# Order of the query projections, the readiness rule for head-pair factors, and the length of the projection tail in the attention/convolution phase

A Trainium2 kernel in Tile, reviewed for correctness before it was run.

## The reference

~~~python
import jax, jax.numpy as jnp
from jax import lax
import numpy as np
D_MODEL = 1024
BATCH = 1
SEQ = 1024
DEPTH = 2
N_HEADS = 16
N_KV_HEADS = 2
HEAD_DIM = 64
GROUP = N_HEADS // N_KV_HEADS
ROT_DIM = HEAD_DIM // 4
ROPE_THETA = 500000.0
WINDOW = 128
BLOCK = 128
CONV_CH = D_MODEL // 2
CONV_WIDTH = 31
D_FF = -(-(8 * D_MODEL) // (3 * 256)) * 256
EPS = 1e-6
Q_W = N_HEADS * HEAD_DIM
KV_W = N_KV_HEADS * HEAD_DIM
IN_W = Q_W + 2 * KV_W + 2 * CONV_CH + 2 * D_MODEL
SPLITS = tuple(int(s) for s in np.cumsum([Q_W, KV_W, KV_W, CONV_CH, CONV_CH, D_MODEL])[:])
kernel_name = "hybrid_swa_sink_conformer_gated"
def rmsnorm(x, g):
    xf = x.astype(jnp.float32)
    y = xf * lax.rsqrt(jnp.mean(xf * xf, axis=-1, keepdims=True) + EPS)
    return (y * g.astype(jnp.float32)).astype(x.dtype)
def layernorm(x, g, b):
    xf = x.astype(jnp.float32)
    mu = jnp.mean(xf, axis=-1, keepdims=True)
    var = jnp.mean(jnp.square(xf - mu), axis=-1, keepdims=True)
    y = (xf - mu) * lax.rsqrt(var + EPS)
    return (y * g.astype(jnp.float32) + b.astype(jnp.float32)).astype(x.dtype)
def rope_tables(seq):
    inv_freq = ROPE_THETA ** (-jnp.arange(0, ROT_DIM, 2, dtype=jnp.float32) / ROT_DIM)
    ang = jnp.arange(seq, dtype=jnp.float32)[:, None] * inv_freq[None, :]
    return jnp.cos(ang), jnp.sin(ang)
def partial_rope(x, cos, sin):
    half = ROT_DIM // 2
    c = cos[None, :, None, :].astype(x.dtype)
    s = sin[None, :, None, :].astype(x.dtype)
    x1, x2, xp = x[..., :half], x[..., half:ROT_DIM], x[..., ROT_DIM:]
    return jnp.concatenate([x1 * c - x2 * s, x2 * c + x1 * s, xp], axis=-1)
def sliding_window_attention(q, k, v, sinks):
    B, T = q.shape[0], q.shape[1]
    nb = T // BLOCK
    qb = q.reshape(B, nb, BLOCK, N_KV_HEADS, GROUP, HEAD_DIM)
    def band(t):
        tp = jnp.pad(t, ((0, 0), (BLOCK, 0), (0, 0), (0, 0)))
        tp = tp.reshape(B, nb + 1, BLOCK, N_KV_HEADS, HEAD_DIM)
        return jnp.concatenate([tp[:, :-1], tp[:, 1:]], axis=2)
    kb, vb = band(k), band(v)
    scale = HEAD_DIM ** -0.5
    s = jnp.einsum('bnqkgd,bnskd->bnkgqs', qb, kb,
                   preferred_element_type=jnp.float32) * scale
    qi = jnp.arange(BLOCK)[:, None]
    sj = jnp.arange(2 * BLOCK)[None, :]
    rel = qi + BLOCK - sj
    kpos = jnp.arange(nb)[:, None, None] * BLOCK - BLOCK + sj
    mask = (rel >= 0) & (rel < WINDOW) & (kpos >= 0)
    s = jnp.where(mask[None, :, None, None], s, -jnp.inf)
    sink = sinks.astype(jnp.float32).reshape(N_KV_HEADS, GROUP)[None, None, :, :, None, None]
    m = jnp.maximum(jnp.max(s, axis=-1, keepdims=True), sink)
    p = jnp.exp(s - m)
    p = p / (jnp.sum(p, axis=-1, keepdims=True) + jnp.exp(sink - m))
    o = jnp.einsum('bnkgqs,bnskd->bnqkgd', p.astype(v.dtype), vb)
    return o.reshape(B, T, N_HEADS * HEAD_DIM)
def conformer_conv(u, ug, w_dw, b_dw, ln_g, ln_b, w_pw):
    a = u * jax.nn.sigmoid(ug)
    y = lax.conv_general_dilated(
        a, w_dw[:, None, :].astype(a.dtype), window_strides=(1,),
        padding=[(CONV_WIDTH - 1, 0)],
        dimension_numbers=('NWC', 'WIO', 'NWC'),
        feature_group_count=CONV_CH) + b_dw.astype(a.dtype)
    y = layernorm(y, ln_g, ln_b)
    y = jax.nn.silu(y)
    return jnp.einsum('btc,cd->btd', y, w_pw)
def setup_inputs(seed: int = 0) -> dict:
    key = jax.random.key(seed)
    ks = jax.random.split(key, 16)
    f32 = jnp.float32
    def nrm(k, shape, scale):
        return jax.random.normal(k, shape, f32) * scale
    return {
        "x": nrm(ks[0], (BATCH, SEQ, D_MODEL), 1.0),
        "norm_mix": 1.0 + nrm(ks[1], (DEPTH, D_MODEL), 0.02),
        "w_in": nrm(ks[2], (DEPTH, D_MODEL, IN_W), D_MODEL ** -0.5),
        "q_norm": 1.0 + nrm(ks[3], (DEPTH, HEAD_DIM), 0.02),
        "k_norm": 1.0 + nrm(ks[4], (DEPTH, HEAD_DIM), 0.02),
        "sinks": nrm(ks[5], (DEPTH, N_HEADS), 0.5),
        "conv_w": nrm(ks[6], (DEPTH, CONV_WIDTH, CONV_CH), CONV_WIDTH ** -0.5),
        "conv_b": nrm(ks[7], (DEPTH, CONV_CH), 0.02),
        "conv_ln_g": 1.0 + nrm(ks[8], (DEPTH, CONV_CH), 0.02),
        "conv_ln_b": nrm(ks[9], (DEPTH, CONV_CH), 0.02),
        "w_conv_out": nrm(ks[10], (DEPTH, CONV_CH, D_MODEL), CONV_CH ** -0.5),
        "w_out": nrm(ks[11], (DEPTH, D_MODEL, D_MODEL), D_MODEL ** -0.5),
        "norm_ffn": 1.0 + nrm(ks[12], (DEPTH, D_MODEL), 0.02),
        "w_gate_up": nrm(ks[13], (DEPTH, D_MODEL, 2 * D_FF), D_MODEL ** -0.5),
        "w_down": nrm(ks[14], (DEPTH, D_FF, D_MODEL), D_FF ** -0.5),
    }
def reference(x, norm_mix, w_in, q_norm, k_norm, sinks, conv_w, conv_b, conv_ln_g,
              conv_ln_b, w_conv_out, w_out, norm_ffn, w_gate_up, w_down):
    B, T = x.shape[0], x.shape[1]
    cos, sin = rope_tables(T)
    for l in range(DEPTH):
        h = rmsnorm(x, norm_mix[l])
        proj = jnp.einsum('btd,de->bte', h, w_in[l])
        q, k, v, u, ug, ga, gb = jnp.split(proj, SPLITS, axis=-1)
        q = q.reshape(B, T, N_HEADS, HEAD_DIM)
        k = k.reshape(B, T, N_KV_HEADS, HEAD_DIM)
        v = v.reshape(B, T, N_KV_HEADS, HEAD_DIM)
        q = partial_rope(rmsnorm(q, q_norm[l]), cos, sin)
        k = partial_rope(rmsnorm(k, k_norm[l]), cos, sin)
        a_out = sliding_window_attention(q, k, v, sinks[l])
        c_out = conformer_conv(u, ug, conv_w[l], conv_b[l], conv_ln_g[l],
                               conv_ln_b[l], w_conv_out[l])
        merged = jax.nn.sigmoid(ga) * a_out + jax.nn.sigmoid(gb) * c_out
        x = x + jnp.einsum('btd,de->bte', merged, w_out[l])
        h2 = rmsnorm(x, norm_ffn[l])
        gu = jnp.einsum('btd,df->btf', h2, w_gate_up[l])
        g, up = jnp.split(gu, 2, axis=-1)
        x = x + jnp.einsum('btf,fd->btd', jax.nn.silu(g) * up, w_down[l])
    return x
_drawn_inputs = setup_inputs
def setup_inputs(seed=0):
    import zlib
    import numpy as np
    out = dict(_drawn_inputs(seed))
    spreads = {}
    factors = {'norm_mix': 4.544,
     'q_norm': 8.0,
     'k_norm': 8.0,
     'sinks': 28.707,
     'conv_b': 3.132,
     'conv_ln_g': 5.149,
     'conv_ln_b': 5.727,
     'norm_ffn': 2.893}
    for name, (base, spread) in spreads.items():
        noise = np.random.default_rng([zlib.crc32(name.encode()), seed]).standard_normal(out[name].shape)
        drawn = base * np.exp(spread * noise) if base else spread * noise
        out[name] = __import__('jax').numpy.asarray(drawn.astype(out[name].dtype))
    for name, factor in factors.items():
        out[name] = (out[name] * factor).astype(out[name].dtype)
    return out
~~~

## The kernel before

This version deadlocked:

~~~text
DeadlockException: Deadlock detected!
Tile a_2059 (needed by I-2060, InstMemset from kernel.py::418) is waiting for a slot of tag 'a' (without tag= or offset=, a tile's tag is its name) of pool 'ap' (bufs=2); all of that tag's slots are held by a_1453, a_904.
Tile wl_614 (needed by I-616, InstTensorTensor from kernel.py::119) is waiting for a slot of tag 'wl' (without tag= or offset=, a tile's tag is its name) of pool 'w' (bufs=2); all of that tag's slots are held by wl_360, wl_475.
Tile rot_466 (needed by I-467, InstDMACopy from kernel.py::333) is waiting for a slot of tag 't4' of pool 't' (bufs=4); all of that tag's slots are held by k32_348, q32_463, sqh_462, v32_450.
Tile raw_702 (needed by I-703, InstDMACopy from kernel.py::110) is waiting for a slot of tag 'raw' (without tag= or offset=, a tile's tag is its name) of pool 'w' (bufs=2); all of that tag's slots are held by raw_472, raw_611.
Tile ptv_499 (needed by I-500, InstMatmult from kernel.py::398) is waiting for a slot of tag 'pT' of pool 'psm' (bufs=1); all of that tag's slots are held by ptk_491.
Tile wh_704 (needed by I-706, InstTensorCopy from kernel.py::118) is waiting for a slot of tag 'wh' (without tag= or offset=, a tile's tag is its name) of pool 'w' (bufs=3); all of that tag's slots are held by wh_359, wh_474, wh_613.
If the tiles on a line above must be live at the same time, raise bufs= for their tag or give some of them another tag.
[cut]
~~~

Parts that the change does not touch are left out, as marked.

~~~python
import heapq
import itertools
from contextlib import ExitStack
import numpy as np
import concourse.bass as bass
import concourse.tile as tile
from concourse import mybir
from concourse.masks import make_identity
from concourse._compat import with_exitstack
F32 = mybir.dt.float32
F32R = mybir.dt.float32r
U32 = mybir.dt.uint32
AF = mybir.ActivationFunctionType
ALU = mybir.AluOpType
AX = mybir.AxisListType
PSUM = bass.MemoryType.PSUM
DRAM = bass.MemoryType.DRAM
P = 128
T = 1024
D = 1024
DEPTH = 2
KD = D // P
NB = T // P
HD = 64
NH = 16
CC = 4
CW = 31
DFF = 2816
NF = DFF // P
EPS = 1e-6
NEG = -1.0e30
HALF = 512
V_GM = 0
V_GF = 8
V_GQ = 16
V_GK = 20
V_CB = 21
V_LG = 25
V_LB = 29
V_CWT = 33
V_SK = V_CWT + CC * CW
V_IN = V_SK + NH
NV = V_IN + 4 * 8
W_Q, W_K, W_V, W_U, W_UG, W_GA, W_GB = 0, 8, 9, 10, 14, 18, 26
@with_exitstack
def trunk(ctx, tc, xT, win, wcv, wout, wgu, wdn, vecs, cosT, sinT, cosQ, sinQ, outT):
    nc = tc.nc
    def pool(name, bufs=1, space=None, stack=None, side=None):
        kw = dict(name=name, bufs=bufs, reuse_waits="tile")
        if side is not None:
            kw["side"] = side
        if space is not None:
            kw["space"] = space
        if space is DRAM:
            kw.pop("reuse_waits")
        return (stack or ctx).enter_context(tc.tile_pool(**kw))
# ... lines 57 to 62 left out
    ident = cst.tile([P, P], F32, name="ident")
    make_identity(nc, ident)
    onesD = cst.tile([P, 1], F32, name="onesD")
    nc.gpsimd.memset(onesD, 1.0 / D)
    onesC = cst.tile([P, 1], F32, name="onesC")
    nc.gpsimd.memset(onesC, 1.0 / HALF)
    onesmat = cst.tile([P, P], F32, name="onesmat")
    nc.gpsimd.memset(onesmat, 1.0)
    meanmat = cst.tile([P, P], F32, name="meanmat")
    nc.gpsimd.memset(meanmat, 1.0 / HALF)
    blk1 = cst.tile([P, 2], F32, name="blk1")
# ... lines 74 to 76 left out
    mprev = cst.tile([P, P], F32, name="mprev")
# ... lines 78 to 80 left out
    mneg = cst.tile([P, P], F32, name="mneg")
# ... lines 82 to 84 left out
    mhalf = cst.tile([P, 16], F32, name="mhalf")
    nc.gpsimd.memset(mhalf, -0.5)
    vec = []
    for l in range(DEPTH):
        v = cst.tile([P, NV], F32, name=f"vec{l}")
# ... lines 90 to 94 left out
    for l in range(DEPTH):
        for j in INPROJ:
            wseq.append((win[l, j], KD * P))
        for i in range(8):
# ... lines 99 to 104 left out
    def fetch(limit=len(wseq)):
        limit = min(limit, wends[part[0]])
        while given[2] < limit and given[2] <= given[0] + AHEAD + 1:
            src, n = wseq[given[2]]
            raw = wp.tile([P, n], F32, tag="raw", bufs=WRAW, name="raw")
# ... lines 110 to 112 left out
        while given[1] < given[2] and given[1] <= given[0] + AHEAD:
            n = wseq[given[1]][1]
            raw = raws.pop(0)
            wh = wp.tile([P, n], F32R, tag="wh", bufs=WHI, name="wh")
            wl = wp.tile([P, n], F32R, tag="wl", bufs=WLO, name="wl")
# ... lines 118 to 127 left out
    def piece(src, n=HALF, eng=None):
        hi = fw.tile([P, n], F32R, tag="phi", bufs=NPC, name="phi")
        nc.scalar.copy(hi, src)
        lo = fw.tile([P, n], F32R, tag="plo", bufs=NPC, name="plo")
        (eng or nc.gpsimd).tensor_tensor(out=lo, in0=src, in1=hi.bitcast(F32), op=ALU.subtract)
        return hi, lo
    def wraw(src, n=KD * P):
        r = fw.tile([P, n], F32, tag="fraw", bufs=NRAW, name="fraw")
        nc.sync.dma_start(r, src)
        return r
    def fsum():
        return fw.tile([P, HALF], F32, tag="fs", bufs=4, name="fs")
    def stream(l):
        c0, c1 = slice(0, HALF), slice(HALF, 2 * HALF)
        sub = lambda o, a, b, op=ALU.subtract: nc.vector.tensor_tensor(out=o, in0=a, in1=b, op=op)
        for i, f in enumerate(FORD):
            g, u = wraw(wgu[l, f]), wraw(wgu[l, NF + f])
            if i < NCL:
# ... lines 146 to 163 left out
        for _, (a, ac), (b, bc) in DOWN:
            for p in range(NG):
                r = fw.tile([P, D], F32, tag="fraw", bufs=NRAW, name="fraw")
# ... lines 167 to 184 left out
    def after(n, fn):
        at(clock[0] + n, fn)
    busy = set()
    turn = [0]
    def when_free(bank, n, fn):
# ... lines 190 to 195 left out
    def tick():
        clock[0] += 1
        while events and events[0][0] <= clock[0]:
            heapq.heappop(events)[2]()
    def flush():
        while events:
            heapq.heappop(events)[2]()
    def mm3(ps, w, wc, x, first, last, ns=(0, 1)):
        wh, wl = w
        xh, xl = x
        for j, (a, b) in enumerate(((wh, xh), (wh, xl), (wl, xh))):
            for n in ns:
                sl = slice(n * HALF, (n + 1) * HALF)
                nc.tensor.matmul(ps[:, sl], a[:, wc], b[:, sl],
                                 start=first and j == 0, stop=last and j == 2)
    def pstile(wide=False):
        turn[0] = (turn[0] + 1) % 3 if wide else 0
        if wide and turn[0] == 2:
            return psm.tile([P, 4, 2 * P], F32, tag="S", bufs=1, name="ps").rearrange("p a b -> p (a b)")
        return psm.tile([P, T], F32, tag="ps", bufs=2, name="ps")
    def ps_pT(name):
        return psm.tile([P, HALF], F32, tag="pT", bufs=1, name=name)
    def ps_o(name):
        return psm.tile([P, HALF], F32, tag="po", bufs=1, name=name)
# ... lines 220 to 228 left out
    def t4(name):
        return tp.tile([P, T], F32, tag="t4", bufs=T4, name=name)
    def pair(tag_i):
        h = hlp.tile([P, T], F32R, tag="hl", bufs=16, name=f"h{tag_i}")
        l_ = hlp.tile([P, T], F32R, tag="hl", bufs=16, name=f"l{tag_i}")
# ... lines 234 to 257 left out
    def rsqrt_eps(pss, out):
        tmp = sm.tile([P, NB], F32, tag="rse", name="rse")
# ... lines 260 to 273 left out
    for l in range(DEPTH):
# ... lines 275 to 280 left out
        if l == 0:
# ... lines 282 to 288 left out
            xin = [ip.tile([P, T], F32, name=f"xi{e}") for e in range(KD)]
# ... lines 290 to 303 left out
        e64 = mp.tile([P, NB], F32, name="e64")
        R = mp.tile([P, T], F32, name="R")
        lsum = mp.tile([P, T], F32, name="lsum")
        yd = [dp.tile([P, T], F32, name=f"yd{l}_{c}") for c in range(CC)]
        zd = [dp.tile([P, T], F32, name=f"zd{l}_{c}") for c in range(CC)]
        mA = [dp.tile([P, T], F32, name=f"mA{l}_{i}") for i in range(8)]
        sB = [dp.tile([P, T], F32, name=f"sB{l}_{i}") for i in range(8)]
        qr = [dp.tile([2, 2, 8, 8, T], F32, name=f"qr{l}_{g}") for g in range(2)]
        qn = [dp.tile([2, 3 * P, T], F32, name=f"qn{l}_{g}") for g in range(2)]
        att = ExitStack()
        ap_ = pool("ap", 1, None, att)
        def norm_a():
            rtok = sm.tile([P, NB], F32, tag="rtok", name="rtok")
# ... lines 317 to 322 left out
        def tables(cos, sin):
            ts = [ap_.tile([P, T], F32, tag="A", bufs=AB, name=n) for n in ("ct", "st_")]
# ... lines 325 to 344 left out
        kh = [ap_.tile([P, T], F32R, name=f"kh{h}") for h in range(2)]
        kl = [ap_.tile([P, T], F32R, name=f"kl{h}") for h in range(2)]
        vv = ap_.tile([P, NB, 2, P], F32R, name="vv")
        def keys(ps):
# ... lines 349 to 356 left out
            f8 = sm.tile([P, 16], F32, tag="f8", name="f8")
            def norm():
                fk = sm.tile([P, 16], F32, tag="fk", name="fk")
                ssb = sm.tile([P, NB, 2], F32, tag="ssb", name="ssb")
# ... lines 361 to 412 left out
        def conv_g(c, ps):
# ... lines 414 to 416 left out
            a = ap_.tile([P, T + CW - 1], F32, tag="a", bufs=2, name="a")
# ... lines 418 to 420 left out
        def conv_taps():
            for c in range(CC):
                while c not in avals:
                    yield 0
                a = avals.pop(c)
                w0 = V_CWT + c * CW
                y = ap_.tile([P, T], F32, tag="y", bufs=YB, name="y")
# ... lines 428 to 436 left out
                        else:
                            nc.gpsimd.tensor_tensor(out=lsum, in0=lsum, in1=y, op=ALU.add)
                        nc.sync.dma_start(yd[c], y)
                    yield 1
            while True:
                yield 0
        taps = conv_taps()
        conv_done = [0]
        def tap(when):
            if next(taps):
                conv_done[0] += 1
                when += TS
            else:
                when += 0.5
            if conv_done[0] < CC * CW:
                at(when, lambda: tap(when))
            else:
                when_free('pT', LN1, ln_mean)
        def ln_mean():
            ys = {}
            def load(c):
                ys[c] = ap_.tile([P, T], F32, tag="a", bufs=2, name="y")
                nc.sync.dma_start(ys[c], yd[c])
            def mean(n):
                sl = slice(n * HALF, (n + 1) * HALF)
                pb = ps_pT("pmu")
                nc.tensor.matmul(pb, meanmat, lsum[:, sl], start=True, stop=True)
                nc.scalar.copy(lsum[:, sl], pb)
            def center(c):
                y = ys[c]
                nc.vector.tensor_tensor(out=y, in0=y, in1=lsum, op=ALU.subtract)
                sq = s2 if c == 0 else t4("sq")
                nc.scalar.activation(sq, y, AF.Square)
                nc.sync.dma_start(yd[c], y)
                if c > 0:
                    after(2, lambda: nc.vector.tensor_tensor(out=s2, in0=s2, in1=sq, op=ALU.add))
                if c < 2:
                    load(c + 2)
            def var():
                rln = sm.tile([P, NB], F32, tag="rln", name="rln")
                rsqrt_eps(tokmean(ps_o("pssl"), s2, onesC), rln)
                load(0)
                load(1)
                def spread():
                    dg = diag(rln)
                    for n in range(2):
                        when_free('pT', 1.5 + 2 * n, lambda n=n: bcast_half(ps_pT("pb"), dg, lsum, n))
                after(4, spread)
                for c in range(CC):
                    after(10 + LC[c], lambda c=c: out(c))
            def out(c):
                y = ys[c]
                nc.vector.tensor_tensor(out=y, in0=y, in1=lsum, op=ALU.mult)
                nc.scalar.activation(y, y, AF.Silu, bias=V(V_LB + c), scale=V(V_LG + c))
                nc.sync.dma_start(zd[c], y)
                if c < 2:
                    load(c + 2)
            s2 = ap_.tile([P, T], F32, tag="y", bufs=YB, name="s2")
            load(0)
            load(1)
            mean(0)
            when_free('pT', 2, lambda: mean(1))
            for c in range(CC):
                after(4 + LC[c], lambda c=c: center(c))
            when_free('po', 4 + LC[3] + 6, var)
        qready = {}
        ssq = {}
        qtab = []
        units_done = [0]
        def queries(t, ps):
            g, m = t // 4, t % 4
            gain = V(V_GQ + m)
            if t == 0:
                qtab.extend(tables(cosQ, sinQ))
            sq = t4("sqh")
            def store(*x):
                for w in range(2):
                    dst = qn[g][w, (m - 1) * P:m * P] if m else qr[g][w].rearrange("s h r t -> (s h r) t")
                    nc.sync.dma_start(dst, x[w])
            if m:
                hi, lo = (ap_.tile([P, T], F32R, tag=f"q{w}", bufs=1, name=f"q{w}") for w in "hl")
                nc.scalar.activation(hi, ps, AF.Copy, scale=gain)
                nc.scalar.activation(sq, ps, AF.Square)
                def rest():
                    nc.vector.scalar_tensor_tensor(out=lo, in0=ps, scalar=gain, in1=hi.bitcast(F32),
                                                   op0=ALU.mult, op1=ALU.subtract)
                    store(hi.bitcast(F32), lo.bitcast(F32))
                after(QL, rest)
            else:
                q32 = t4("q32")
                nc.scalar.activation(q32, ps, AF.Copy, scale=gain)
                nc.scalar.activation(sq, ps, AF.Square)
                rot = rope(q32, [(0, HD, HD), (HD, 0, HD)], qtab)
                def split():
                    rope_add(q32, rot)
                    hi = t4("q0h")
                    nc.scalar.copy(hi.bitcast(F32R), q32)
                    after(1.5, lambda: low(hi))
                def low(hi):
                    nc.vector.tensor_tensor(out=q32.bitcast(F32R), in0=q32, in1=hi, op=ALU.subtract)
                    store(hi, q32)
                after(QSP, split)
            def norm():
                pss = headnorm(sq, V(V_IN + 8 * m, 8), 8)
                if m == 0:
                    ssq[g] = sm.tile([P, NB, 8], F32, tag="ssq", bufs=2, name="ssq")
                    base = e64.unsqueeze(2).broadcast_to([P, NB, 8])
                else:
                    base = ssq[g]
                busy.add('po')
                def add():
                    nc.vector.tensor_tensor(out=ssq[g], in0=pss, in1=base, op=ALU.add)
                    busy.remove('po')
                    for i in ((), (0,), (1,), (2, 3))[m]:
                        factors(g, i)
                after(QN2, add)
            when_free('po', QN, norm)
        def factors(g, p):
            i = 4 * g + p
            if units_done[0] < 4 * (i - 1):
                after(1, lambda: factors(g, p))
                return
            fq = sm.tile([P, 16], F32, tag="fq", bufs=3, name="fq")
            nfq = sm.tile([P, 16], F32, tag="nfq", bufs=3, name="nfq")
            sr = sm.tile([P, NB, 2], F32, tag="sr", bufs=3, name="sr")
            own = ssq[g][:, :, 2 * p:2 * p + 2]
            fv = fq.rearrange("p (b h) -> p b h", h=2)
            nc.gpsimd.tensor_tensor(out=fv, in0=own, in1=mhalf.rearrange("p (b h) -> p b h", h=2), op=ALU.pow)
            qs = [ap_.tile([P, T], F32R, tag="qs", bufs=QSB, name=f"qs{h}") for h in range(2)]
            for h in range(2):
                hh = 2 * p + h
                for w in range(2):
                    q = qs[h].bitcast(F32)
                    nc.sync.dma_start(q[w * HD:w * HD + 16], qr[g][w, :, hh])
                    nc.sync.dma_start(q[w * HD + 16:(w + 1) * HD], qn[g][w, hh * 48:(hh + 1) * 48])
            def finish():
                nc.vector.tensor_scalar(out=nfq, in0=fq, scalar1=-1.0, scalar2=None, op0=ALU.mult)
                nc.vector.tensor_tensor(out=sr, in0=own, in1=fv, op=ALU.mult)
                nc.vector.tensor_tensor(
                    out=sr, in0=sr,
                    in1=V(V_SK + 2 * i, 2).unsqueeze(1).broadcast_to([P, NB, 2]), op=ALU.mult)
            after(4, finish)
            at(clock[0] + 5, lambda: qready.update({i: (fq, nfq, sr, qs)}))
        def units():
            n = units_done[0]
            if n // 4 not in qready:
                after(0.5, units)
                return
            unit_s(n // 4, n % 4)
            units_done[0] += 1
            if n < 31:
                after(SP, units)
        Av = {}
        def unit_s(i, j):
            fq, nfq, sr, qs = qready[i]
            hk = i // 4
            if j == 0:
                Av[i] = ap_.tile([P, T], F32, tag="A", bufs=AB, name="A")
            S = psm.tile([P, 4, 2 * P], F32, tag="S", bufs=1, name="S")
            for n in range(4):
                b, h = 2 * j + n // 2, n % 2
                qb = qs[h][:, b * P:(b + 1) * P]
                c0 = P if b == 0 else 0
                ks = slice(b * P - P + c0, (b + 1) * P)
                nc.tensor.matmul(S[:, n, c0:], qb, kh[hk][:, ks], start=True, stop=False)
                nc.tensor.matmul(S[:, n, c0:], qb, kl[hk][:, ks], start=False, stop=True)
            sc = ap_.tile([P, 4, P + 1], F32, tag="sc", bufs=SCB, name="sc")
            nc.gpsimd.tensor_copy(sc[:, :, P], sr[:, 2 * j:2 * j + 2].rearrange("p b h -> p (b h)"))
            f0 = 2 if j == 0 else 0
            nc.scalar.copy(sc[:, f0:, 0:P], S[:, f0:, P:])
            den = sm.tile([P, 4], F32, tag="den", bufs=3, name="den")
            def top():
                if j == 0:
                    nc.vector.tensor_tensor(out=sc[:, 0:2, 0:P], in0=S[:, 0:2, P:],
                                            in1=mneg.unsqueeze(1).broadcast_to([P, 2, P]), op=ALU.add)
                nc.vector.copy_predicated(
                    sc[:, f0:, 0:P], mprev.bitcast(U32).unsqueeze(1).broadcast_to([P, 4 - f0, P]),
                    S[:, f0:, 0:P])
                mx = sm.tile([P, 4], F32, tag="mx", name="mx")
                nc.vector.tensor_reduce(out=mx, in_=sc, axis=AX.X, op=ALU.max)
                nm = sm.tile([P, 4], F32, tag="nm", name="nm")
                nc.vector.tensor_tensor(out=nm, in0=mx, in1=nfq[:, 4 * j:4 * j + 4], op=ALU.mult)
                for n in range(4):
                    nc.scalar.activation(sc[:, n], sc[:, n], AF.Exp, bias=nm[:, n:n + 1],
                                         scale=fq[:, 4 * j + n:4 * j + n + 1], accum_out=den[:, n:n + 1])
            def norm():
                ri = sm.tile([P, 4], F32, tag="ri", name="ri")
# ... lines 624 to 629 left out
        def unit_t(i, j, sc):
# ... lines 631 to 634 left out
            ph = ap_.tile([P, 4, P], F32R, tag="ph", bufs=1, name="ph")
            nc.scalar.copy(ph, pt)
            pl = ap_.tile([P, 4, P], F32R, tag="pl", bufs=1, name="pl")
            after(0.6, lambda: masks(i, j, pt, ph, pl))
        def masks(i, j, pt, ph, pl):
# ... lines 640 to 642 left out
            for k, src in enumerate((ph, pl)):
                mo = ap_.tile([P, 4, P], F32R, tag=f"mo{k}", bufs=1, name="mo")
# ... lines 645 to 650 left out
        def unit_o(i, j, own, prv):
            hk = i // 4
            A = Av[i]
            busy.add('po')
            po = ps_o("po")
            for bi in range(2):
                b = 2 * j + bi
                terms = [(b, own[0]), (b, own[1])]
                if b > 0:
                    terms += [(b - 1, prv[0]), (b - 1, prv[1])]
                for n, (kb, pm) in enumerate(terms):
                    nc.tensor.matmul(po[:, bi * 2 * P:(bi + 1) * 2 * P], vv[:, kb, hk, :],
                                     pm[:, 2 * bi:2 * bi + 2].rearrange("p n q -> p (n q)"),
                                     start=n == 0, stop=n == len(terms) - 1)
            pov = po.rearrange("p (b h q) -> p b h q", b=2, h=2)
            sh = sm.tile([P, 2, P], F32, tag="sh", bufs=1, name="sh")
            nc.scalar.copy(sh[0:HD], pov[HD:P, :, 0, :])
            nc.scalar.copy(sh[HD:P], pov[0:HD, :, 1, :])
            av = A[:, 2 * j * P:(2 * j + 2) * P].rearrange("p (b q) -> p b q", b=2)
            def add():
                for h in range(2):
                    hs = slice(h * HD, (h + 1) * HD)
                    nc.vector.tensor_tensor(out=av[hs], in0=pov[hs, :, h, :], in1=sh[hs], op=ALU.add)
                busy.remove('po')
                done_o.add((i, j))
            after(1.2, add)
        gheld = {}
        def gate(ps):
            g = t4("g")
            nc.vector.tensor_tensor(out=g, in0=ps, in1=R, op=ALU.mult)
            nc.scalar.activation(g, g, AF.Sigmoid)
            return g
        done_o = set()
        def mul_a(i):
            if (i, 3) not in done_o:
                after(1, lambda: mul_a(i))
                return
            g = gheld.pop(i)
            nc.gpsimd.tensor_tensor(out=g, in0=g, in1=Av.pop(i), op=ALU.mult)
            nc.sync.dma_start(mA[i], g)
        wk, wv = next_w(), next_w()
        psk = pstile()
        psv = psm.tile([P, 4, 2 * P], F32, tag="S", bufs=1, name="psv").rearrange("p a b -> p (a b)")
        both = ((wk, psk), (wv, psv))
        steps = [(k, (0, 1), both) for k in range(KD)]
        if l > 0:
            steps = [(k, (0, 1), both) for k in range(4, KD)] + [(k, (0,), both) for k in range(4)]
            steps += [(k, (1,), (x,)) for x in both for k in range(4)]
        for i, (k, ns, wps) in enumerate(steps):
            for w, ps in wps:
                mm3(ps, w, slice(k * P, (k + 1) * P), xs[k], i == 0, k == steps[-1][0], ns)
            if i < 7:
                tick()
        after(0 if l else NA, norm_a)
        dve = ExitStack()
        dve.enter_context(tc.manual_schedule(engines={mybir.EngineType.DVE}))
        keys(psk)
        tick()
        def project(j):
            ps = inproj()
            if j < W_K:
                queries(j, ps)
            elif W_U <= j < W_UG:
                conv_u(j - W_U, ps)
            elif W_UG <= j < W_GA:
                conv_g(j - W_UG, ps)
            elif W_GA <= j < W_GB:
                gheld[j - W_GA] = gate(ps)
                mul_a(j - W_GA)
            else:
                nc.sync.dma_start(sB[j - W_GB], gate(ps))
        for idx, j in enumerate(INPROJ[2:-TAIL]):
            if idx == 0:
                after(NV_, lambda: values(psv))
            project(j)
            if j == W_UG:
                tap(clock[0] + 2)
            if j == W_Q + 1:
                after(S0, units)
            tick()
        while events:
            tick()
        assert conv_done[0] == CC * CW
        dve.close()
        att.close()
        zp_s = ExitStack()
        zp = pool("zp", 1, None, zp_s)
        zs = []
        for c in range(CC):
            z = zp.tile([P, T], F32, tag="z", bufs=4, name="z")
            nc.sync.dma_start(z, zd[c])
            zh = zp.tile([P, T], F32R, name=f"zh{c}")
            nc.scalar.copy(zh, z)
            zl = zp.tile([P, T], F32R, name=f"zl{c}")
            nc.vector.tensor_tensor(out=zl, in0=z, in1=zh.bitcast(F32), op=ALU.subtract)
            zs.append((zh, zl))
        for j in INPROJ[-TAIL:]:
            project(j)
            tick()
        ms = []
        for i in range(8):
            ga = zp.tile([P, T], F32, tag="ga", bufs=3, name="ga")
            nc.sync.dma_start(ga, mA[i])
            gb = zp.tile([P, T], F32, tag="gb", bufs=3, name="gb")
            nc.sync.dma_start(gb, sB[i])
            ps = dense(zs, True)
            nc.vector.tensor_tensor(out=gb, in0=ps, in1=gb, op=ALU.mult)
            nc.vector.tensor_tensor(out=gb, in0=gb, in1=ga, op=ALU.add)
            ms.append(split_plain(gb, f"m{i}"))
        zp_s.close()
        mix.close()
        lft = ExitStack()
        fw = pool("fw", 1, None, lft)
        fstream = stream(l)
        xst = ExitStack()
        xp = pool("xp", 1, None, xst)
        xacc = [xp.tile([P, T], F32, name=f"xa{e}") for e in range(KD)]
        xsp = [dp.tile([P, T], F32, name=f"xs{l}_{e}") for e in range(KD)]
        actd = [dp.tile([P, T], F32, name=f"act{l}_{f}") for f in range(NF)]
        tdn = [dp.tile([P, T], F32, name=f"td{l}_{f}") for f in range(NF)]
        sdn = [dp.tile([P, D], F32, name=f"sd{l}_{f}") for f in range(NF)]
        for e in range(KD):
            nc.sync.dma_start(xacc[e], xT[e] if l == 0 else xnx[e])
            ps = dense(ms, True)
            if e >= KD - 3:
                ahead(2 * (e - KD + 4))
            nc.vector.tensor_tensor(out=xacc[e], in0=xacc[e], in1=ps, op=ALU.add)
            nc.sync.dma_start(xsp[e], xacc[e])
            tick()
        rgt.close()
        psx.close()
        rgt = ExitStack()
        psf = ExitStack()
        fps = pool("fps", 1, PSUM, psf)
        def bank(name="b"):
            return fps.tile([P, HALF], F32, tag="b", bufs=8, name=name)
        def prod(ps, a, ai, bh, bl, first, last):
            ah, al = a
            for j, (w, x) in enumerate(((ah, bh), (ah, bl), (al, bh))):
                nc.tensor.matmul(ps, w[:, ai * P:(ai + 1) * P], x, start=first and j == 0,
                                 stop=last and j == 2, skip_group_check=True)
        def prod4(ps, a, b, first, last):
            for k in range(4):
                prod(ps, a, k, b[0][:, k], b[1][:, k], first and k == 0, last and k == 3)
        bp = pool("bp", 1, None, rgt, "right")
        B = {}
        for n in ("11", "21", "22"):
            B[n] = [bp.tile([P, 4, HALF], F32R, name=f"B{n}{w}") for w in "hl"]
# ... lines 799 to 801 left out
        B["12"] = [b12p.tile([P, 4, HALF], F32R, name=f"B12{w}") for w in "hl"]
# ... lines 803 to 815 left out
        R = fp.tile([P, T], F32, name="R")
        def fnorm():
            rtok = sm.tile([P, NB], F32, tag="rtok", name="rtok")
# ... lines 819 to 863 left out
        def block_sums(p, when):
            lo, up = (fq.tile([P, D], F32, tag=f"dw{k}", bufs=1, name="dw") for k in range(2))
# ... lines 866 to 876 left out
        for n in ("t1", "t2", "t3", "t4"):
            B[n] = [btp.tile([P, 4, HALF], F32R, name=f"B{n}{w}") for w in "hl"]
        for f in FORD[:NCL]:
# ... lines 880 to 883 left out
            for m in range(2):
                bs = [bank(), bank()]
                held.append(bs)
                for kk in range(2):
                    a = next_p()
                    for k in range(4):
                        for n in range(2):
                            bb = B[f"{1 + kk}{1 + n}"]
                            prod(bs[n], a, k, bb[0][:, k], bb[1][:, k], kk == 0 and k == 0, kk == 1 and k == 3)
                        tick()
            gu = [t4("g"), t4("u")]
            for m, bs in enumerate(held):
                for n, sl in enumerate((h0, h1)):
                    nc.vector.tensor_tensor(out=gu[m][:, sl], in0=bs[n], in1=R[:, sl], op=ALU.mult)
            finish(f, *gu)
        b12.close()
        fq = pool("fq", 1, None, fst)
        def half(name):
            return fq.tile([P, HALF], F32, tag="c", bufs=4, name=name)
        dve = ExitStack()
        dve.enter_context(tc.manual_schedule(engines={mybir.EngineType.DVE}))
        add = lambda o, x, y, op=ALU.add: nc.vector.tensor_tensor(out=o, in0=x, in1=y, op=op)
        for i, f in enumerate(FORD):
            if i < NCL:
                continue
# ... lines 909 to 954 left out
        if not last:
            wp = pool("w", 1, None, rgt, "right")
            hlp = pool("hl", 1, None, rgt, "right")
            xnx = [dp.tile([P, T], F32, name=f"xn{e}") for e in range(KD)]
# ... lines 959 to 962 left out
        us = [da.tile([P, HALF], F32, name=f"us{e}") for e in range(4)]
        u3 = [da.tile([P, HALF], F32, name=f"u3{e}") for e in range(4)]
        begun = set()
        def half_of(e, n):
            x = da.tile([P, HALF], F32, tag="x", bufs=6, name="x")
            nc.sync.dma_start(x, xsp[e][:, hv[n]])
            return x
        def done(e, n, x):
# ... lines 971 to 977 left out
            nc.vector.scalar_tensor_tensor(out=l_, in0=x, scalar=g, in1=h.bitcast(F32),
                                           op0=ALU.mult, op1=ALU.subtract)
            if n not in begun:
                begun.add(n)
                nc.scalar.activation(acc[:, hv[n]], x, AF.Square)
            else:
                nc.scalar.activation(x, x, AF.Square)
                nc.vector.tensor_tensor(out=acc[:, hv[n]], in0=acc[:, hv[n]], in1=x, op=ALU.add)
        def evict(name, e, b):
            add = lambda o, x, y, op=ALU.add: nc.vector.tensor_tensor(out=o, in0=x, in1=y, op=op)
            if name == "p1":
                nc.scalar.copy(us[e], b)
            elif name == "p6":
                add(us[e], b, us[e])
            elif name == "p7":
                add(u3[e], b, us[e])
            elif name == "p2":
                x = left[e]
                add(x, x, b)
                done(e, 0, x)
            elif name == "p5":
                x = left[e]
                add(x, x, u3[e])
                add(x, x, b)
                done(e + 4, 1, x)
            elif name == "p4":
                x = left[e]
                add(x, x, b, ALU.subtract)
                done(e + 4, 0, x)
            else:
                x = left[e]
                add(x, x, b)
                done(e, 1, x)
        left = {}
        for n, (name, _, _) in enumerate(DOWN):
            bs = bk[4 * (n % 2):4 * (n % 2) + 4]
            go, end = name not in ("p2", "p3"), name not in ("p1", "p5")
            fl = FL if name == "p3" else 1
            for p in range(NG - fl):
                w, a = next_p(), next_p()
                for e in range(4):
                    prod(bs[e], w, e, a[0], a[1], go and p == 0, False)
                if 1 <= p < 5 and name in HALVES:
                    up, n = HALVES[name]
                    left[p - 1] = half_of(p - 1 + up, n)
                if 4 <= p < 8 and name in ("p3", "p4"):
                    x, u = left[p - 4], us[p - 4] if name == "p3" else u3[p - 4]
                    nc.vector.tensor_tensor(out=x, in0=x, in1=u, op=ALU.add)
            wa = [(next_p(), next_p()) for _ in range(fl)]
            for e in range(4):
                for i, (w, a) in enumerate(wa):
                    prod(bs[e], w, e, a[0], a[1], False, end and i == fl - 1)
                evict(name, e, bs[e])
                tick()
        dst.close()
        lft.close()
        psf.close()
NG = NF // 2
FORD = [f for p in range(NG) for f in (p, p + NG)]
DOWN = [("p1", (0, (0, 0)), (0, (0, 0))), ("p6", (1, (0, 0)), (1, (1, 1))), ("p2", (0, (1, 0)), (0, (1, 0))),
        ("p7", (1, (0, 1)), (1, (0, 1))), ("p5", (1, (1, 1)), (1, (0, 0))), ("p4", (0, (1, 1)), (1, (1, 0))),
        ("p3", (1, (1, 0)), (0, (1, 1)))]
HALVES = {"p2": (0, 0), "p5": (4, 1), "p4": (4, 0), "p3": (0, 1)}
NCL = 2
NPC = 7
PAHEAD = 5
NRAW = 4
FL = 3
_u = [W_U + c for c in range(CC)]
_ug = [W_UG + c for c in range(CC)]
_ga = [W_GA + i for i in range(8)]
_gb = [W_GB + i for i in range(8)]
INPROJ = [W_K, W_V, 0, 1, 4, _u[0], _ug[0], 2, _u[1], 3, _ug[1], _ga[0], _u[2], 5, _ug[2], _ga[1], 6, _gb[0], _ga[2],
          7, _ga[3], _u[3], _ug[3], _ga[4], _gb[1], _gb[2], _ga[5], _gb[3], _gb[4], _ga[6], _gb[5], _ga[7],
          _gb[6], _gb[7]]
_E = mybir.EngineType
MAN = {_E.PE}
AB = 2
AHEAD = 1
TD, AD = 9, 5.5
S0 = 14
YB = 2
QL, QN2 = 1.5, 1.5
SP = 5.6
TAIL = 1
T1, T2, SCB = 2.2, 4.5, 2
QSP = 7
TS = 1.42
LN1 = 7
LC = (0, 2, 7, 9)
NA = 2
NV_ = 7
FN = 6
QN = 5
QSB = 4
WRAW, WHI, WLO, T4 = 2, 3, 2, 4
def _tables():
    inv = (500000.0 ** (-np.arange(0, 16, 2) / 16)).astype(np.float32)
    ang = np.arange(T, dtype=np.float32)[:, None] * inv[None, :]
    c = np.cos(ang.astype(np.float64)).astype(np.float32).T
    s = np.sin(ang.astype(np.float64)).astype(np.float32).T
    ct = np.ones((P, T), np.float32)
    st = np.zeros((P, T), np.float32)
    for o in (0, HD):
        ct[o:o + 8] = c
        ct[o + 8:o + 16] = c
        st[o:o + 8] = -s
        st[o + 8:o + 16] = s
    cq, sq = np.tile(c, (16, 1)), np.tile(s, (16, 1))
    sq[:HD] *= -1
    return ct, st, cq, sq
def _query_rows():
    r = np.arange(NH * HD).reshape(2, 8, HD)
    out = []
    for g in range(2):
        out.append(r[g][:, :16].reshape(8, 2, 8).transpose(1, 0, 2).ravel())
        out.append(r[g][:, 16:].ravel())
    return np.concatenate(out)
def _tiles(w, k, n):
    L = w.shape[0]
    return np.ascontiguousarray(
        w.reshape(L, k, P, n, P).transpose(0, 3, 2, 1, 4).reshape(L, n, P, k * P))
def _layout(i):
    i = {k: np.asarray(v) for k, v in i.items()}
    vecs = np.zeros((DEPTH, P, NV), np.float32)
    rows = _query_rows()
    for l in range(DEPTH):
        v = vecs[l]
        v[:, V_GM:V_GM + 8] = i["norm_mix"][l].reshape(8, P).T
        v[:, V_GF:V_GF + 8] = i["norm_ffn"][l].reshape(8, P).T
        for m in range(4):
            v[:, V_GQ + m] = i["q_norm"][l][rows[m * P:(m + 1) * P] % HD]
            v[:, V_IN + 8 * m:V_IN + 8 * m + 8] = rows[m * P:(m + 1) * P, None] // HD == np.arange(8)
        v[:, V_GK] = np.tile(i["k_norm"][l], 2)
        v[:, V_CB:V_CB + CC] = i["conv_b"][l].reshape(CC, P).T
        v[:, V_LG:V_LG + CC] = i["conv_ln_g"][l].reshape(CC, P).T
        v[:, V_LB:V_LB + CC] = i["conv_ln_b"][l].reshape(CC, P).T
        v[:, V_CWT:V_CWT + CC * CW] = i["conv_w"][l].reshape(CW, CC, P).transpose(2, 1, 0).reshape(P, CC * CW)
        v[:, V_SK:V_SK + NH] = np.broadcast_to(i["sinks"][l][None, :], (P, NH))
    ct, st, cq, sq = _tables()
    win = i["w_in"].copy()
    win[:, :, :NH * HD] = win[:, :, rows]
    return dict(
        xT=np.ascontiguousarray(i["x"][0].T).reshape(KD, P, T),
        win=_tiles(win, KD, 34),
        wcv=_tiles(i["w_conv_out"], CC, 8),
        wout=_tiles(i["w_out"], KD, 8),
        wgu=_tiles(i["w_gate_up"], KD, 2 * NF),
        wdn=np.ascontiguousarray(i["w_down"]).reshape(DEPTH, NF, P, D),
        vecs=vecs, cosT=ct, sinT=st, cosQ=cq, sinQ=sq,
    )
def kernel(**inputs):
    import concourse.bacc as _bacc
    from concourse.bass_utils import run_bass_kernel_spmd as _run
# ... lines 1132 to 1134 left out
    for name, a in arrays.items():
        args[name] = nc.dram_tensor(name, a.shape, F32, kind="ExternalInput").ap()
    args["outT"] = nc.dram_tensor("outT", (KD, P, T), F32, kind="ExternalOutput").ap()
# ... lines 1138 to 1142 left out
~~~

## The change

The previous version ran out of `t4` slots: the rotary query tile came straight after keys and values, and its `rot` tile needed a fifth slot. This version projects query tile 1, which needs only one `t4` tile, before tile 0, so that key and value scratch can drain first. To allow any order, the first tile of a group to arrive seeds `ssq`, the cos/sin tables are loaded on the first rotary tile, and each head pair starts once every query tile it needs is in `normed`. One more gate projection moves into the tail, after the attention pool is closed.

~~~diff
--- before.py
+++ after.py
@@ -502,12 +502,13 @@
         qready = {}
         ssq = {}
         qtab = []
         units_done = [0]
+        normed = [set(), set()]
         def queries(t, ps):
             g, m = t // 4, t % 4
             gain = V(V_GQ + m)
-            if t == 0:
+            if m == 0 and not qtab:
                 qtab.extend(tables(cosQ, sinQ))
             sq = t4("sqh")
             def store(*x):
                 for w in range(2):
@@ -537,19 +538,21 @@
                     store(hi, q32)
                 after(QSP, split)
             def norm():
                 pss = headnorm(sq, V(V_IN + 8 * m, 8), 8)
-                if m == 0:
+                if g not in ssq:
                     ssq[g] = sm.tile([P, NB, 8], F32, tag="ssq", bufs=2, name="ssq")
                     base = e64.unsqueeze(2).broadcast_to([P, NB, 8])
                 else:
                     base = ssq[g]
                 busy.add('po')
                 def add():
                     nc.vector.tensor_tensor(out=ssq[g], in0=pss, in1=base, op=ALU.add)
                     busy.remove('po')
-                    for i in ((), (0,), (1,), (2, 3))[m]:
-                        factors(g, i)
+                    normed[g].add(m)
+                    for i, need in enumerate(({0, 1}, {0, 1, 2}, {0, 2, 3}, {0, 3})):
+                        if m in need and need <= normed[g]:
+                            factors(g, i)
                 after(QN2, add)
             when_free('po', QN, norm)
         def factors(g, p):
             i = 4 * g + p
@@ -724,9 +727,9 @@
                 after(NV_, lambda: values(psv))
             project(j)
             if j == W_UG:
                 tap(clock[0] + 2)
-            if j == W_Q + 1:
+            if {W_Q, W_Q + 1} <= set(INPROJ[2:idx + 3]) and j in (W_Q, W_Q + 1):
                 after(S0, units)
             tick()
         while events:
             tick()
@@ -1046,9 +1049,9 @@
 _u = [W_U + c for c in range(CC)]
 _ug = [W_UG + c for c in range(CC)]
 _ga = [W_GA + i for i in range(8)]
 _gb = [W_GB + i for i in range(8)]
-INPROJ = [W_K, W_V, 0, 1, 4, _u[0], _ug[0], 2, _u[1], 3, _ug[1], _ga[0], _u[2], 5, _ug[2], _ga[1], 6, _gb[0], _ga[2],
+INPROJ = [W_K, W_V, 1, 0, 4, _u[0], _ug[0], 2, _u[1], 3, _ug[1], _ga[0], _u[2], 5, _ug[2], _ga[1], 6, _gb[0], _ga[2],
           7, _ga[3], _u[3], _ug[3], _ga[4], _gb[1], _gb[2], _ga[5], _gb[3], _gb[4], _ga[6], _gb[5], _ga[7],
           _gb[6], _gb[7]]
 _E = mybir.EngineType
 MAN = {_E.PE}
@@ -1058,9 +1061,9 @@
 S0 = 14
 YB = 2
 QL, QN2 = 1.5, 1.5
 SP = 5.6
-TAIL = 1
+TAIL = 2
 T1, T2, SCB = 2.2, 4.5, 2
 QSP = 7
 TS = 1.42
 LN1 = 7
~~~

## The check

The check is the build for the chip, then a run in the instruction-level simulator with its race detector on. The run must end, and the outputs must be finite and agree with the reference within bounds. The ways it can end:

A. it passes
B. a data race: two accesses to the same memory (SBUF, PSUM or DRAM) that nothing orders, a PSUM bank conflict among them
C. a semaphore race: a wait that different increments can meet, or an increment or clear that is not ordered with a wait and can change what the wait sees
D. deadlock or hang: instructions wait on each other for ever, whether the build finds the cycle, the simulator stops, or the run times out
E. NaN or inf turns up in an output or on the way
F. wrong values: finite, but they differ from the reference by more than the check allows
G. a read of memory that was never written or still holds another tile's data, or an access out of bounds
H. the build refuses the kernel: no space, an operand or instruction that the hardware rules do not allow, or a check of the builder such as low-precision accumulation
I. the chip stops the program with an error

## The review, before the run

Events run at whole ticks, and `tick` pops everything with time <= clock. The instruction numbers in the old deadlock report fit seven ticks inside a projection and one after it. Let c0 be the clock at the start of the loop's first trip. Queries of trip 0 are then coded at c0+7, of trip 1 at c0+15, of trip 2 at c0+23.

**DRAM staging `qr[0]`, the place that deserves the least trust.**
- Its only writer is `store(hi, q32)` in `low`, reached from `queries(0)`. Its reader is `factors`: `nc.sync.dma_start(q[w * HD:w * HD + 16], qr[g][w, :, hh])`.
- Tile derives dependencies from the order in which code is traced, so the write must be traced first.
- Let t0 = c0+15, when tile 0 is handled.
- Write: `after(QSP, split)` with QSP = 7 runs at t0+7. `after(1.5, lambda: low(hi))` falls at t0+8.5 and runs at tick t0+9.
- Read: `when_free('po', QN, norm)` runs at t0+5. `after(QN2, add)` falls at t0+6.5 and runs at tick t0+7, ahead of `split`.
- In `add`, `normed[0]` becomes {0, 1}, `{0, 1}` passes, and `factors(0, 0)` runs at once, since its guard is `units_done[0] < -4`.
- The reload of heads 0 and 1 is therefore traced two ticks before `qr[0]` has any writer. Tile sees a read with nothing before it, then a later write ordered behind that read.
- Nothing visible delays it: tile 1 holds `po` only from c0+12 to c0+14, and `units` starts at c0+29.
- In the old order tile 0 stored at c0+16 and `factors(0, 0)` came from tile 1 at c0+22, so the gap was hidden. `normed` records that the sum of squares is done, not that the rotated rows are stored.
- Tiles with m >= 1 are safe: `after(QL, rest)` stores at +2, well before +7.
- Group 1 is safe: tile 4 stores at c0+32 and tile 5 comes many trips later. Pairs 1 to 3 of group 0 are also later.

So rows 0..15 and 64..79 of the first `qs` tiles come from a DRAM tile that was never written. It shows as a refused read, or as NaN entering S.

**`t4`, 4 slots.**
- At c0+7 the known live tiles are k32, v32 and tile 1's sqh, so the old five-way demand is gone. That sqh is freed by the head-norm matmul at c0+12.
- At c0+15 tile 0 wants sqh, q32 and rot. This needs the key/value transposes, which began near c0+10, to have mostly drained. The left-out code decides that, so some deadlock risk stays.
- At c0+23 the candidates are q0h, q32 of tile 0, sqh and q32 of tile 4, and then rot: five for four slots. `low` is traced at c0+24. If the rope multiplies sit on the manually ordered DVE, they precede it. The sqh of tile 4 is still freed by PE's head-norm at c0+28, which needs no later DVE work. This looks like a stall, not a cycle.

**Checked and sound.**
- Need sets: a pair takes 96 of the 384 `qn` rows. Pairs 0..3 touch m = 1; 1,2; 2,3; 3, plus 0. The sets match, and each pair fires once because of `m in need`.
- `ssq` seeding: the first arrival adds `e64`, later ones accumulate. Both adds are on the manually ordered DVE.
- Tables: `m == 0 and not qtab` loads once, at tile 0, before `rope`.
- `units` start: true only at idx 1 (`INPROJ[2:4]` = {1, 0}), so it is scheduled once.
- TAIL = 2: the two tail entries are gb6 and gb7. They use `R`, `t4` and PSUM pools still open after `att.close()`, and weights are fetched in the same `INPROJ` order.
- `po` and `pT`: the `busy` add/remove pairs are unchanged. No PSUM collision is introduced.
- Numerics: later adds to a finished pair's `ssq` add zeros.

Chances: A 3%, B 1%, C 1%, D 20%, E 17%, F 3%, G 49%, H 5%, I 1%.

Forecast: G

## The result

The version produced NaN or inf.

~~~text
NonfiniteError: qr0_0_228 has 16384 nan elements, 100%
~~~

## The repair

A later version passed the same check. Against the failing version:

~~~diff
--- before.py
+++ after.py
@@ -497,29 +497,39 @@
             mean(0)
             when_free('pT', 2, lambda: mean(1))
             for c in range(CC):
                 after(4 + LC[c], lambda c=c: center(c))
             when_free('po', 4 + LC[3] + 6, var)
         qready = {}
         ssq = {}
         qtab = []
         units_done = [0]
-        normed = [set(), set()]
+        half_done = set()
+        arrived_q = [set(), set()]
+        def arrived(g, m):
+            if (g, m) not in half_done:
+                half_done.add((g, m))
+                return
+            arrived_q[g].add(m)
+            for i, need in enumerate(({0, 1}, {0, 1, 2}, {0, 2, 3}, {0, 3})):
+                if m in need and need <= arrived_q[g]:
+                    factors(g, i)
         def queries(t, ps):
             g, m = t // 4, t % 4
             gain = V(V_GQ + m)
             if m == 0 and not qtab:
                 qtab.extend(tables(cosQ, sinQ))
             sq = t4("sqh")
             def store(*x):
                 for w in range(2):
                     dst = qn[g][w, (m - 1) * P:m * P] if m else qr[g][w].rearrange("s h r t -> (s h r) t")
                     nc.sync.dma_start(dst, x[w])
+                arrived(g, m)
             if m:
                 hi, lo = (ap_.tile([P, T], F32R, tag=f"q{w}", bufs=1, name=f"q{w}") for w in "hl")
                 nc.scalar.activation(hi, ps, AF.Copy, scale=gain)
                 nc.scalar.activation(sq, ps, AF.Square)
                 def rest():
                     nc.vector.scalar_tensor_tensor(out=lo, in0=ps, scalar=gain, in1=hi.bitcast(F32),
                                                    op0=ALU.mult, op1=ALU.subtract)
                     store(hi.bitcast(F32), lo.bitcast(F32))
                 after(QL, rest)
@@ -542,22 +552,19 @@
                 if g not in ssq:
                     ssq[g] = sm.tile([P, NB, 8], F32, tag="ssq", bufs=2, name="ssq")
                     base = e64.unsqueeze(2).broadcast_to([P, NB, 8])
                 else:
                     base = ssq[g]
                 busy.add('po')
                 def add():
                     nc.vector.tensor_tensor(out=ssq[g], in0=pss, in1=base, op=ALU.add)
                     busy.remove('po')
-                    normed[g].add(m)
-                    for i, need in enumerate(({0, 1}, {0, 1, 2}, {0, 2, 3}, {0, 3})):
-                        if m in need and need <= normed[g]:
-                            factors(g, i)
+                    arrived(g, m)
                 after(QN2, add)
             when_free('po', QN, norm)
         def factors(g, p):
             i = 4 * g + p
             if units_done[0] < 4 * (i - 1):
                 after(1, lambda: factors(g, p))
                 return
             fq = sm.tile([P, 16], F32, tag="fq", bufs=3, name="fq")
             nfq = sm.tile([P, 16], F32, tag="nfq", bufs=3, name="nfq")
~~~

## Why

**The fault.** `factors` reloads rotated query rows from the DRAM tile `qr[g]`, but nothing makes it wait for the store that fills that tile. It is started in `add` by `normed[g].add(m)` and the test `need <= normed[g]`. `normed` records only that a tile's sum of squares has been added. The rotated rows of an m = 0 tile are stored on a separate chain of events: `after(QSP, split)`, then `after(1.5, lambda: low(hi))`, then `store(hi, q32)`.

**Order of events.** Let t0 be the clock when tile 0 is handled; `clock[0]` moves in steps of one.
- `when_free('po', QN, norm)` with QN = 5 runs at t0+5 if `po` is free.
- `after(QN2, add)` with QN2 = 1.5 falls at t0+6.5 and is popped at tick t0+7, ahead of `split` at t0+7.
- Tile 1 came one trip earlier in the new `INPROJ`, so `normed[0]` becomes {0, 1}. Pair 0 needs {0, 1}, and its guard is `units_done[0] < -4`, so `factors(0, 0)` runs at t0+7.
- `low` falls at t0+8.5 and is popped at t0+9. Only there is the first write to `qr[0]` traced.

Tile takes dependencies from the order in which instructions are traced. It therefore sees the reload with no writer before it, and a later write that must wait for the reload. In the old order pair 0 was started by tile 1, one trip after tile 0, which hid the missing condition.

**The message.** `qr` is allocated as `[2, 2, 8, 8, T]`. One reload, `qr[g][w, :, hh]`, covers 2 × 8 × 1024 = 16384 elements. The tool reports "qr0_0_228 has 16384 nan elements, 100%": the name is layer 0, group 0, the count is one reload, and every element of it is unwritten. The simulator fills memory that was never written with NaN, so the fault appears as NaN at the DMA source. The tile 1 rows in `qn[0]` were stored at +2 from their own trip, so they were in place.

**The repair.** `normed` is replaced by `arrived(g, m)`, called once at the end of `store` and once in `add`. The first call only enters `(g, m)` in `half_done`. The second puts m into `arrived_q[g]` and tests the need sets. For tile 0 the second call now comes from `store` at t0+9, after both DMA writes have been traced. The reload is then traced behind its writer and Tile orders the two. This cures the fault, because readiness now covers both things that `factors` consumes. For m ≥ 1 the store comes first, so `add` still starts the pair as before.

The new `INPROJ` order, the `ssq` seeding, the table condition, the `units` condition and `TAIL = 2` all stay in the version that passed. The new order exposes the gap, but those lines need no repair. The failing version was built and simulated, so the earlier slot deadlock had gone.

**Not settled.** Which of the four `qr` reloads was reported is not shown. Layer 1 has the same code and would be expected to fail alike, not run. `when_free` is left out. The run shows only that it did not delay `norm` enough to reverse the order.

## On a chip

Yes: the reload would fetch whatever bytes HBM held at `qr[0]`, and the first head pair would compute its scores from them, with no error promised. This rests on the code, where the later store is ordered behind the read; nothing shown says what that memory would hold.

## The review in hindsight

The review found the cause: it placed `factors(0, 0)` at t0+7, `low` at t0+9, and concluded that the first reload "is therefore traced two ticks before `qr[0]` has any writer". The deciding step was noticing that `normed` "records that the sum of squares is done, not that the rotated rows are stored".

It chose letter G, and the result is E. The slip is "It shows as a refused read, or as NaN entering S", followed by 49% for G and 17% for E. The review itself called the source "a DRAM tile that was never written". `qr{l}_{g}` is a tile of its own name, and no earlier tile's data was identified there. In the simulator the never-written bytes of this DRAM tile hold NaN. That points to the non-finite check, and it fired on the reload's source before S was involved.

The seven-ticks claim rests on working that is not shown, but the decisive order is counted from t0 and does not need it. The 20% for a remaining `t4` deadlock did not come true: the build went through.

## What to carry to other kernels

When work is reordered and a readiness flag replaces a fixed order, list every buffer the consumer reads and check that the flag covers the producer of each one. Where dependencies come from trace order, a read traced before its write is not caught as a hazard; it is ordered the wrong way round. Count the delays of each deferred chain from the same starting tick, for the tile that now arrives last. In the simulator, a DRAM staging tile read before anything has written it can show as NaN, and an element count equal to one DMA's slice points to the group of reads to look at; on a chip neither sign is promised.
